# A change to a kernel

A Trainium2 kernel in Tile. Each change is traced through the code before it is run; then its result is given, and at the end why.

## The inputs

From the reference program:

~~~python
D_MODEL = 1024
BATCH = 1
SEQ = 512
DEPTH = 2
HEAD_DIM = 64
DIL_PAIRS = ((128, 1), (512, 4), (2048, 16))
N_DIL_GROUPS = len(DIL_PAIRS)
DIL_HEADS_PER_GROUP = 4
DIL_HEADS = N_DIL_GROUPS * DIL_HEADS_PER_GROUP
SB_HEADS = 4
DIL_WIDTH = DIL_HEADS * HEAD_DIM
SB_WIDTH = SB_HEADS * HEAD_DIM
DIL_OUT_WIDTH = DIL_HEADS_PER_GROUP * HEAD_DIM
N_BRANCHES = 2
IN_COLS = 3 * DIL_WIDTH + 3 * SB_WIDTH + N_BRANCHES * D_MODEL
D_FF = 2816
CONV_WIDTH = 3
ROPE_THETA = 500000.0
ROPE_DIM = HEAD_DIM // 4
Q_BLOCK = 128
NORM_EPS = 1e-5
MAX_POS_OFFSET = 4096
MASK_VALUE = -1e30
kernel_name = "hybrid_dilated_stickbreaking_convffn"
_drawn_inputs = setup_inputs
def setup_inputs(seed: int = 0) -> dict:
    key = jax.random.key(seed)
    ks = jax.random.split(key, 16)
    f32 = jnp.float32
    nrm = lambda k, shape, s: jax.random.normal(k, shape, f32) * s
    x = jax.random.normal(ks[0], (BATCH, SEQ, D_MODEL), f32)
    offset = jax.random.randint(ks[1], (BATCH, 1), 0, MAX_POS_OFFSET, dtype=jnp.int32)
    positions = offset + jnp.arange(SEQ, dtype=jnp.int32)[None, :]
    return {
        "x": x,
        "positions": positions,
        "norm_mix": 1.0 + nrm(ks[2], (DEPTH, D_MODEL), 0.05),
        "w_in": nrm(ks[3], (DEPTH, D_MODEL, IN_COLS), D_MODEL ** -0.5),
        "b_gate": nrm(ks[4], (DEPTH, N_BRANCHES * D_MODEL), 0.1),
        "w_proj_a": nrm(ks[5], (DEPTH, DIL_OUT_WIDTH, D_MODEL), DIL_OUT_WIDTH ** -0.5),
        "w_proj_b": nrm(ks[6], (DEPTH, SB_WIDTH, D_MODEL), SB_WIDTH ** -0.5),
        "w_out": nrm(ks[7], (DEPTH, D_MODEL, D_MODEL), D_MODEL ** -0.5),
        "norm_ffn": 1.0 + nrm(ks[8], (DEPTH, D_MODEL), 0.05),
        "w_up": nrm(ks[9], (DEPTH, D_MODEL, 2 * D_FF), D_MODEL ** -0.5),
        "conv_w": nrm(ks[10], (DEPTH, CONV_WIDTH, D_FF), CONV_WIDTH ** -0.5),
        "conv_b": nrm(ks[11], (DEPTH, D_FF), 0.02),
        "w_down": nrm(ks[12], (DEPTH, D_FF, D_MODEL), D_FF ** -0.5),
        "norm_final": 1.0 + nrm(ks[13], (D_MODEL,), 0.05),
    }
def setup_inputs(seed=0):
    import zlib
    import numpy as np
    out = dict(_drawn_inputs(seed))
    spreads = {}
    factors = {'b_gate': 2.758, 'conv_b': 4.159}
    for name, (base, spread) in spreads.items():
        noise = np.random.default_rng([zlib.crc32(name.encode()), seed]).standard_normal(out[name].shape)
        drawn = base * np.exp(spread * noise) if base else spread * noise
        out[name] = __import__('jax').numpy.asarray(drawn.astype(out[name].dtype))
    for name, factor in factors.items():
        out[name] = (out[name] * factor).astype(out[name].dtype)
    return out
~~~

## The kernel

This version passes the check below.

~~~python
import math
from contextlib import ExitStack, nullcontext
import numpy as np
import concourse.bass as bass
import concourse.tile as tile
from concourse import mybir
from concourse._compat import with_exitstack
F32 = mybir.dt.float32
F32R = mybir.dt.float32r
BF16 = mybir.dt.bfloat16
I32 = mybir.dt.int32
AF = mybir.ActivationFunctionType
ALU = mybir.AluOpType
AX = mybir.AxisListType
PSUM = bass.MemoryType.PSUM
L = 2
T = 512
D = 1024
KD = 8
FF = 2816
MF = 22
EPS = 1e-5
NEG = -1e30
GROUPS = (4, 4, 4, 4, 3, 3)
ND = 3
V_CHUNKS = (6, 7, 8, 11)
NRING = 12
NG = 13
NVT = 6
NB = 32
NRAW = 5
H = (slice(0, 256), slice(256, 512))
LNEXP = "natural_log_exp_and_others"
MIX_ORDER = (("gate", 0), ("gate", 1), ("gate", 2), ("p", 0), ("gate", 3), ("p", 1), ("p", 2), ("p", 3))
CONVS = {0: (0, 1), 1: (2, 3, 4)}
RB_K = 3
SB_K = 3
SB_K0 = 5
SS_M, RB_M = 1, 7
NV = 120
MAGIC = 12582912.0
PI_LO = 3.1415925
C_ID, C_M0, C_M2, C_TRI, C_STR, C_INV, C_SGN = 0, 128, 384, 512, 640, 768, 769
C_N = 770
SHUF = [i + 8 if i % 16 < 8 else i - 8 for i in range(32)]
def ffn_order():
    out, prev, g0 = [], None, 0
    for n in GROUPS:
        for i in range(n):
            out.append(("up", g0, n, g0 + i))
            if prev:
                out += [("dn", *prev, c) for c in range(4 * i // n, 4 * (i + 1) // n)]
        prev, g0 = (g0, n), g0 + n
    return out + [("dn", *prev, c) for c in range(2)]
def weight_plan():
    plan = []
    c256 = lambda c: [(256 * c, 256 * c + 256)]
    for c in (9, 10, 11, 6, 0, 3, 7, 1, 4, 8, 2, 5):
        plan.append(("in", range(KD), c256(c)))
    for what, mp in MIX_ORDER:
        if what == "gate":
            plan.append(("in", range(KD), c256(12 + mp)))
            plan.append(("in", range(KD), c256(16 + mp)))
        else:
            plan.append(("p", range(4), c256(mp)))
    for c in range(4):
        plan.append(("out", range(KD), c256(c)))
    for what, g0, n, c in ffn_order():
        if what == "up":
            plan.append(("up", range(KD), [(128 * c, 128 * c + 128), (FF + 128 * c, FF + 128 * c + 128)]))
        elif g0 + n < MF:
            plan.append(("dn", range(g0, g0 + n), c256(c)))
        else:
            plan.append(("dn", range(g0, g0 + n), [(512 * c, 512 * c + 512)]))
    return plan
def plan_cols(p):
    return len(p[1]) * sum(b - a for a, b in p[2])
def shape_constants():
    c = np.zeros((128, C_N), np.float32)
    p = np.arange(128)[:, None]
    f = np.arange(128)[None, :]
    c[:, C_ID:C_ID + 128] = p == f
    c[:, C_M0:C_M0 + 128] = np.where(f >= p, 0.0, NEG)
    c[:, C_M0 + 128:C_M0 + 256] = np.where(f <= p, 0.0, NEG)
    c[:, C_M2:C_M2 + 128] = np.where((f <= p) & (p % 4 == f % 4), 0.0, NEG)
    c[:, C_TRI:C_TRI + 128] = np.where(p >= f, -1.0, 0.0)
    c[:, C_STR:C_STR + 128] = np.where(p < f, 0.0, NEG)
    inv = [float.fromhex(h) for h in ("0x1.0p+0", "0x1.8d275ep-3", "0x1.34119p-5", "0x1.ddee9cp-8",
                                      "0x1.72ba44p-10", "0x1.1f91fp-12", "0x1.be2188p-15", "0x1.5a0f4ep-17")]
    for r in range(128):
        c[r, C_INV] = inv[r % 8]
        c[r, C_SGN] = -1.0 if r % 16 < 8 else 1.0
    return c
@with_exitstack
def trunk(ctx: ExitStack, tc: tile.TileContext, xt_d, pos_d, cst_d, vec_d, w_d, out_d):
    nc = tc.nc
    V, S, G, PE = nc.vector, nc.scalar, nc.gpsimd, nc.tensor
    one = ctx.enter_context(tc.tile_pool(name="one", bufs=1))
    wp = ctx.enter_context(tc.tile_pool(name="wp", bufs=3))
    sp = ctx.enter_context(tc.tile_pool(name="sp", bufs=1))
    tp = ctx.enter_context(tc.tile_pool(name="tp", bufs=2))
    dp = ctx.enter_context(tc.tile_pool(name="dp", bufs=1, space=bass.MemoryType.DRAM))
    pa = ctx.enter_context(tc.tile_pool(name="pa", bufs=4, space=PSUM))
    pt = ctx.enter_context(tc.tile_pool(name="pt", bufs=4, space=PSUM))
    cnt = [0]
    def nm(s):
        cnt[0] += 1
        return f"{s}_{cnt[0]}"
    def slot(name, dt=F32):
        return sp.tile([128, 512], dt, tag="g", name=nm(name), bufs=NG)
    def vslot(name, dt=F32):
        return sp.tile([128, 512], dt, tag="v", name=nm(name), bufs=NVT)
    def vslot_r(name):
        return vslot(name, F32R)
    def bslot(name, dt=F32):
        return sp.tile([128, 512], dt, tag="b", name=nm(name), bufs=NB)
    def bslot_r(name):
        return bslot(name, F32R)
    def scratch(name, dt=F32):
        return temp(name, dt, bufs=4, tag="S")
    def temp(name, dt=F32, bufs=None, shape=(128, 512), tag=None):
        return tp.tile(list(shape), dt, tag=tag or name, name=nm(name), bufs=bufs)
    def acc():
        return pa.tile([128, 512], F32, tag="acc", name=nm("acc"))
    def att(name):
        return pt.tile([128, 512], F32, tag="att", name=nm(name))
    cst = one.tile([128, C_N], F32, name="cst")
    vec = one.tile([128, L * NV + 8], F32, name="vec")
    nc.scalar.dma_start(vec, vec_d)
    pre = S.preload_act_table_set(LNEXP)
    x_dram = dp.tile([128, KD, T], F32, name="x_dram")
    def x_tiles():
        return [sp.tile([128, 2, T], F32, tag="x", name=nm("x"), bufs=4) for _ in range(4)]
    xp = x_tiles()
    x = [xp[k // 2][:, k % 2] for k in range(KD)]
    nc.sync.dma_start(xp[0][:, 0], xt_d[:, 0])
    ident = cst[:, C_ID:C_ID + 128]
    ones = one.tile([128, 128], F32, name="ones")
    V.memset(ones, 1.0)
    eps_t = one.tile([128, 1], F32, name="eps_t")
    V.memset(eps_t, EPS)
    half_pi = one.tile([128, 1], F32, name="half_pi")
    V.memset(half_pi, math.pi / 2)
    Ct = one.tile([128, T], F32, name="Ct")
    St = one.tile([128, T], F32, name="St")
    def rope_tables(after):
        pf = temp("pf", tag="s1")
        V.tensor_copy(pf[0:1], pos[0:1])
        ps = att("pos")
        PE.matmul(ps, ones[0:1], pf[0:1], start=True, stop=True)
        ang = temp("t1", tag="s1")
        V.tensor_scalar(ang, ps, cst[:, C_INV:C_INV + 1], None, op0=ALU.mult)
        kf = temp("t2", tag="ss")
        V.tensor_scalar(kf, ang, 1.0 / (2 * math.pi), MAGIC, op0=ALU.mult, op1=ALU.add)
        V.tensor_scalar(kf, kf, -MAGIC, None, op0=ALU.add)
        c1 = 6.28125
        c2 = float(np.float32(np.round((2 * math.pi - c1) * 2.0 ** 20) / 2.0 ** 20))
        c3 = 2 * math.pi - c1 - c2
        for c in (c1, c2, c3):
            V.scalar_tensor_tensor(ang, kf, -c, ang, op0=ALU.mult, op1=ALU.add)
        V.tensor_scalar(ang, ang, PI_LO, -PI_LO, op0=ALU.min, op1=ALU.max)
        with tc.issue_after(after):
            S.activation(St, ang, AF.Sin)
        V.tensor_scalar(St, St, cst[:, C_SGN:C_SGN + 1], None, op0=ALU.mult)
        ab = temp("t3", tag="ss")
        S.activation(ab, ang, AF.Abs)
        return preload(S.activation(Ct, ab, AF.Sin, bias=half_pi, scale=-1.0))
    def nat(ap):
        return ap.rearrange("p (i r) -> p r i", r=4)
    def per(ap):
        return ap.rearrange("p (r i) -> p r i", r=4)
    def norm_split(k, gcol, st):
        h, lo = bslot_r("xh"), bslot_r("xl")
        g = vec[:, gcol + k:gcol + k + 1]
        S.activation(h, x[k], AF.Copy, scale=g)
        V.scalar_tensor_tensor(lo, x[k], g, h.bitcast(F32), op0=ALU.mult, op1=ALU.subtract)
        st["x", k] = (h, lo)
    def slot_r(name):
        return slot(name, F32R)
    def sq_sum(k, st):
        a = st.setdefault("a", [])
        if k < 2:
            a.append(scratch("sqa"))
            S.activation(a[k], x[k], AF.Square)
        else:
            q = temp("sq", tag="ta")
            S.activation(q, x[k], AF.Square)
            (V if k % 2 else G).tensor_tensor(a[k % 2], a[k % 2], q, ALU.add)
    def preload(after):
        with tc.issue_after(after.ins):
            return S.preload_act_table_set(LNEXP)
    def r_cols(sums, n, pre):
        ps = att("ss")
        for c in range(n):
            for i, a in enumerate(sums):
                PE.matmul(ps[:, c:c + 1], a[:, 128 * c:128 * c + 128], ones[:, 0:1], start=i == 0, stop=i == len(sums) - 1)
        v, y, t = (temp(w, shape=(128, 8))[:, :n] for w in ("nv", "ny", "nt"))
        V.tensor_scalar(v, ps[:, :n], 1.0 / D, EPS, op0=ALU.mult, op1=ALU.add)
        with tc.issue_after(pre.ins):
            S.activation(y, v, AF.Ln)
        S.activation(y, y, AF.Exp, scale=-0.5)
        V.scalar_tensor_tensor(t, y, -0.5, v, op0=ALU.mult, op1=ALU.mult)
        V.tensor_tensor(t, t, y, ALU.mult)
        V.scalar_tensor_tensor(y, t, 1.5, y, op0=ALU.add, op1=ALU.mult)
        return y
    last_row = [None]
    def r_rows(y, n):
        rp = att("rb")
        for b in range(n):
            last_row[0] = PE.transpose(rp[:, 128 * b:128 * b + 128], y[:, b:b + 1].to_broadcast([128, 128]), ident)
        return rp
    def rsq(st, pre):
        y = r_cols(st["a"], 4, pre)
        r = one.tile([128, T], F32, tag="rbc", name=nm("rbc"), bufs=1)
        rbc = S.activation(r, r_rows(y, 4), AF.Copy)
        return r, y, rbc
    wpos = [0]
    plan = weight_plan()
    offs = np.cumsum([0] + [plan_cols(p) for p in plan])
    def wraw(what, between=None):
        l, i = divmod(wpos[0], len(plan))
        wpos[0] += 1
        assert plan[i][0] == what
        n, out = plan_cols(plan[i]), []
        for c in range(0, n, 1024):
            e = min(n, c + 1024)
            raw = wp.tile([128, 1024], F32, tag="raw", name=nm("raw"), bufs=NRAW)
            o = int(offs[i]) + c
            if between and c == 0:
                nc.sync.dma_start(raw[:, :512], w_d[l, :, o:o + 512])
                between()
                nc.sync.dma_start(raw[:, 512:], w_d[l, :, o + 512:o + 1024])
            else:
                nc.sync.dma_start(raw[:, :e - c], w_d[l, :, o:o + e - c])
            out += [raw[:, a:min(a + 512, e - c)] for a in range(0, e - c, 512)]
        return out, len(plan[i][1])
    def wsplit(src, n=512):
        hi = wp.tile([128, 512], F32R, tag="w", name=nm("hi"), bufs=NRING)
        lo = wp.tile([128, 512], F32R, tag="w", name=nm("lo"), bufs=NRING)
        S.activation(hi[:, :n], src, AF.Copy)
        V.tensor_tensor(lo[:, :n], src, hi[:, :n].bitcast(F32), ALU.subtract)
        return hi, lo
    def wchunk(what, raw=None):
        raw, nk = raw or wraw(what)
        parts = [wsplit(a, a.shape[1]) for a in raw]
        def get(m, k):
            i = m * nk + k
            return [t[:, i % 4 * 128:i % 4 * 128 + 128] for t in parts[i // 4]]
        get.rows = lambda k: [t[:, k % 2 * 256:k % 2 * 256 + 256] for t in parts[k // 2]]
        return get
    def proj(ps, w, xs, m, k0=0, cols=slice(0, T), after=None):
        n = len(xs)
        ps = ps[:, cols]
        for k in range(n):
            h, lo = xs[k][0][:, cols], xs[k][1][:, cols]
            a, b = w(m, k0 + k)
            with tc.issue_after(after[0]) if after and k >= after[1] else nullcontext():
                PE.matmul(ps, a, h, start=k == 0, stop=False)
                PE.matmul(ps, a, lo, start=False, stop=False)
                last = PE.matmul(ps, b, h, start=False, stop=k == n - 1)
        return last
    def split(src, mk, name):
        h, lo = mk(name + "h"), mk(name + "l")
        S.activation(h, src, AF.Copy)
        V.tensor_tensor(lo, src, h.bitcast(F32), ALU.subtract)
        return h, lo
    def vproj(w, hv, perm, mk, rt=None):
        vv = []
        for half in range(2):
            ps = acc().rearrange("p (b c) -> p b c", b=2)
            vt = mk("v").rearrange("p (b c) -> p b c", b=2)
            for b2 in range(2):
                b = 2 * half + b2
                def tk(t):
                    if perm:
                        return nat(t)[:, b]
                    return t[:, b * 128:(b + 1) * 128]
                for k in range(KD):
                    h, lo = tk(hv[k][0]), tk(hv[k][1])
                    a, b_ = w.rows(k)
                    PE.matmul(ps[:, b2], h, a, start=k == 0, stop=False)
                    PE.matmul(ps[:, b2], lo, a, start=False, stop=False)
                    PE.matmul(ps[:, b2], h, b_, start=False, stop=k == KD - 1)
                S.activation(vt[:, b2], ps[:, b2], AF.Copy, scale=rt[:, b:b + 1] if rt is not None else 1.0)
            vv += [vt[:, 0], vt[:, 1]]
        return vv
    def rope(q, k, perm):
        v = nat if perm else lambda a: a
        p = per if perm else lambda a: a
        parts = [(16 * (4 * a + 2 * i + j), o[64 * j:64 * j + 16, i]) for a, o in enumerate((q, k)) for i in range(2)
                 for j in range(2)]
        o, t = temp("rot", tag="ta"), temp("t", tag="tb")
        for c, src in parts:
            nc.sync.dma_start(o[c:c + 16], src)
        V.stream_shuffle(t, o, SHUF)
        V.tensor_tensor(p(t), p(t), v(St), ALU.mult)
        V.tensor_tensor(p(o), p(o), v(Ct), ALU.mult)
        V.tensor_tensor(o, o, t, ALU.add)
        for c, dst in parts:
            nc.sync.dma_start(dst, o[c:c + 16])
    def b_ops(hk, BT, hv=None):
        def pair(n, k, src, dst, c):
            hi, lo = dst[0][:, c], dst[1][:, c]
            S.activation(hi, src, AF.Copy)
            V.tensor_tensor(lo, src, hi.bitcast(F32), ALU.subtract)
            if n:
                BT[n, k] = hi, lo
        def plain(k):
            t = bslot_r("Bh"), bslot_r("Bl")
            pair(None, k, hs[k], t, slice(0, T))
            for j in range(2):
                BT[f"{1 + k // 4}{j + 1}", k % 4] = [a[:, H[j]] for a in t]
            if hv is not None:
                hv.append(t)
        tu = [temp("T", tag="s1") for _ in range(2)]
        hs = []
        for k in range(KD):
            hs.append(hk(k))
            if hv is not None:
                plain(k)
            elif k < 4:
                if k % 2 == 0:
                    t = bslot_r("Bh"), bslot_r("Bl")
                pair("11", k, hs[k][:, H[0]], t, H[k % 2])
        q = {(i, j, k): hs[4 * i + k][:, H[j]] for i in range(2) for j in range(2) for k in range(4)}
        yield
        for n, d, a, b in (("1", (0, 0), (0, 1), (0, 0)), ("2", None, (1, 1), (0, 0)), ("3", (0, 1), (1, 1), (0, 1)),
                           ("4", None, (1, 0), None)):
            if n == "4" and hv is None:
                for k in range(4, KD):
                    plain(k)
            for k in range(4):
                if k % 2 == 0:
                    t = bslot_r("Bh"), bslot_r("Bl")
                t2 = tu[k // 2][:, H[k % 2]]
                o = q[(*d, k)] if d else t2
                G.tensor_tensor(o, q[(*a, k)], q[(*b, k)] if b else t2, ALU.subtract)
                pair(n, k, o, t, H[k % 2])
            if n in ("2", "3"):
                yield
        yield
    def sprod(ps, w, BT, n, start):
        a, b = w
        for k in range(4):
            hi, lo = BT[n, k]
            c = slice(128 * k, 128 * k + 128)
            PE.matmul(ps, a[:, c], hi, start=start and k == 0, stop=False, skip_group_check=True)
            PE.matmul(ps, a[:, c], lo, start=False, stop=False, skip_group_check=True)
            PE.matmul(ps, b[:, c], hi, start=False, stop=k == 3, skip_group_check=True)
    def strassen(raw, BT, out, v=lambda a: a):
        a11, a12, a21, a22 = raw
        X, Y, Z, W = (acc()[:, 0:256] for _ in range(4))
        S1 = temp("ss")
        s1 = temp("s1")
        p1, U2 = s1[:, H[0]], s1[:, H[1]]
        G.tensor_tensor(S1, a21, a22, ALU.add)
        sprod(X, wsplit(a11), BT, "11", True)
        S.activation(p1, X, AF.Copy)
        G.tensor_tensor(a21, a11, a21, ALU.subtract)
        V.tensor_tensor(a11, S1, a11, ALU.subtract)
        sprod(Y, wsplit(a11), BT, "2", True)
        V.tensor_tensor(U2, Y, p1, ALU.add)
        sprod(Z, wsplit(S1), BT, "1", True)
        V.tensor_tensor(p1, Z, U2, ALU.add)
        sprod(W, wsplit(a21), BT, "3", True)
        V.tensor_tensor(out(1, 1), v(W), v(p1), ALU.add)
        sprod(X, wsplit(a12), BT, "21", False)
        S.activation(out(0, 0), v(X), AF.Copy)
        G.tensor_tensor(a11, a12, a11, ALU.subtract)
        sprod(Z, wsplit(a11), BT, "22", False)
        V.tensor_tensor(out(0, 1), v(Z), v(U2), ALU.add)
        sprod(W, wsplit(a22), BT, "4", False)
        V.tensor_tensor(out(1, 0), v(W), v(U2), ALU.add)
    def bc(ap, n):
        return ap[:, None, :].to_broadcast([128, n, ap.shape[1]])
    def dil_unit(q, k, vv, us, kbs, mask, mst, dst, num):
        nu, nb = len(us), len(kbs) // len(us)
        W, n = nb * 128, 2 * nu
        u0 = us[0]
        nps = att("num").rearrange("p (n t) -> p n t", n=4)
        pTs = []
        pss = [att("qk") for _ in range(2)]
        for i in range(n):
            u, k0 = us[i // 2], kbs[i // 2 * nb] * 128
            for j in range(2):
                rows = slice(64 * j, 64 * j + 64)
                PE.matmul(pss[j][:, i * W:(i + 1) * W], q[rows, i % 2, u * 128:(u + 1) * 128], k[rows, i % 2, k0:k0 + W],
                          start=True, stop=True)
        for j in range(2):
            sc = scratch("sc")
            scv = sc[:, :n * W].rearrange("p (n w) -> p n w", n=n)
            V.scalar_tensor_tensor(scv, pss[j][:, :n * W].rearrange("p (n w) -> p n w", n=n), 0.125, bc(mask, n),
                                   op0=ALU.mult, op1=ALU.add)
            mj = mst[:, u0:u0 + nu, j::2]
            V.tensor_reduce(mj, scv.rearrange("p (a i) w -> p a i w", i=2), AX.X, ALU.max)
            ng = temp("ng", shape=(128, 4))
            V.tensor_scalar(ng[:, :n].rearrange("p (a i) -> p a i", i=2), mj, -1.0, None, op0=ALU.mult)
            ptp = att("pt").rearrange("p (n t) -> p n t", n=4)
            for i in range(n):
                S.activation(scv[:, i], scv[:, i], AF.Exp, bias=ng[:, i:i + 1],
                             accum_out=dst[:, us[i // 2], 2 * (i % 2) + j:2 * (i % 2) + j + 1])
                for b in range(nb):
                    PE.transpose(ptp[:, i * nb + b], scv[:, i, b * 128:(b + 1) * 128], ident)
            pT = temp("pT", shape=(128, 514), bufs=3, tag="au")[:, 0:512].rearrange("p (n t) -> p n t", n=4)
            S.activation(pT[:, :n * nb], ptp[:, :n * nb], AF.Copy)
            pTs.append(pT)
        for i in range(n):
            for b in range(nb):
                for j in range(2):
                    h = 2 * (i % 2) + j
                    PE.matmul(nps[64 * j:64 * j + 64, i], vv[kbs[i // 2 * nb + b]][:, h * 64:(h + 1) * 64],
                              pTs[j][:, i * nb + b], start=b == 0, stop=b == nb - 1, skip_group_check=True)
        for pr in range(2):
            S.activation(num[pr][:, u0 * 128:(u0 + nu) * 128].rearrange("p (a t) -> p a t", a=nu), nps[:, pr:n:2],
                         AF.Copy)
    def sb_pair(q, k, vv, pr):
        pv = att("pv")
        R = [None, None]
        Rs = [None, None]
        for i in (3, 2, 1, 0):
            n = T - 128 * i
            zs = []
            for j in range(2):
                r0 = 64 * j
                z = att("z")[:, :n]
                PE.matmul(z, k[pr][r0:r0 + 64, i * 128:(i + 1) * 128], q[pr][r0:r0 + 64, i * 128:], start=True,
                          stop=False, skip_group_check=True)
                zs.append(z)
            for j in range(2):
                PE.matmul(zs[j][:, :128], id_b, str_b, start=False, stop=False, skip_group_check=True)
            As = []
            for j in range(2):
                z = zs[j]
                e = temp("e", tag="ta")[:, :n]
                S.activation(e, z, AF.Abs)
                S.activation(e, e, AF.Exp, scale=-1.0)
                S.activation(e, e, AF.Ln, bias=1.0)
                s = scratch("sp")[:, :n]
                V.scalar_tensor_tensor(s, z, 0.0, e, op0=ALU.max, op1=ALU.add)
                sh, sl = slot_r("sh")[:, :n], slot_r("sl")[:, :n]
                S.activation(sh, s, AF.Copy)
                V.tensor_tensor(sl, s, sh.bitcast(F32), ALU.subtract)
                PE.matmul(z, tri, sh, start=False, stop=False, skip_group_check=True)
                PE.matmul(z, tri, sl, start=False, stop=i == 3, skip_group_check=True)
                if i < 3:
                    rh, rl = R[j]
                    PE.matmul(z[:, 128:], neg1, rh, start=False, stop=False, skip_group_check=True)
                    PE.matmul(z[:, 128:], neg1, rl, start=False, stop=True, skip_group_check=True)
                a = temp("A", tag="tb")[:, :n]
                S.activation(a, z, AF.Exp)
                As.append(a)
                if i == 3:
                    R[j] = (sh, sl)
                elif i:
                    G.tensor_tensor(s[:, 128:], s[:, 128:], Rs[j], ALU.add)
                    rh = temp("rh", F32R, shape=(128, 514), bufs=3, tag="au")[:, :n]
                    rl = slot_r("rl")[:, :n]
                    S.activation(rh, s, AF.Copy)
                    V.tensor_tensor(rl, s, rh.bitcast(F32), ALU.subtract)
                    R[j] = (rh, rl)
                Rs[j] = s
            for j in range(2):
                h = 2 * pr + j
                PE.matmul(pv[64 * j:64 * j + 64, i * 128:], vv[i][:, h * 64:(h + 1) * 64], As[j],
                          start=i == 3, stop=i == 0, skip_group_check=True)
        return split(pv, slot_r, "yb")
    vcol = lambda l: l * NV
    st = {}
    first = wraw("in", lambda: nc.sync.dma_start(xp[0][:, 1], xt_d[:, 1]))
    for k in range(2, KD, 2):
        nc.sync.dma_start(xp[k // 2], xt_d[:, k:k + 2])
    nc.sync.dma_start(cst, cst_d)
    pos = temp("pos", I32, tag="ss")
    nc.sync.dma_start(pos[0:1], pos_d)
    for k in range(KD):
        norm_split(k, vcol(0), st)
        sq_sum(k, st)
    tri = one.tile([128, 128], F32R, name="tri")
    V.tensor_copy(tri, cst[:, C_TRI:C_TRI + 128])
    neg1 = one.tile([128, 128], F32R, name="neg1")
    V.tensor_scalar(neg1, ones, -1.0, None, op0=ALU.mult)
    id_b = one.tile([128, 128], BF16, name="id_b")
    V.tensor_copy(id_b, ident)
    str_b = one.tile([128, 128], BF16, name="str_b")
    V.tensor_copy(str_b, cst[:, C_STR:C_STR + 128])
    def final_out(j, y):
        rp = r_rows(y, 2)[:, 0:256]
        for i in range(4):
            o = slot("o").rearrange("p (k t) -> p k t", k=2)
            V.tensor_tensor(o, xp[i][:, :, H[j]], rp[:, None, :].to_broadcast([128, 2, 256]), ALU.mult)
            (nc.sync if i % 2 else nc.scalar).dma_start(out_d[:, 2 * i:2 * i + 2, H[j]], o)
    for l in range(L):
        b0 = vcol(l)
        c_ffn, c_bg, c_cw, c_cb = b0 + 8, b0 + 16, b0 + 32, b0 + 98
        xs = [st["x", k] for k in range(KD)]
        r, rt, rbc = rsq(st, pre)
        def sb_qk(sc, late):
            nonlocal first
            w = wchunk("in", first)
            first = None
            o = []
            for m in range(2):
                ps = acc()
                proj(ps, w, xs, m, after=(last_row[0].ins, 0 if m else SB_K if l else SB_K0) if late else None)
                t = slot("sbq")
                V.scalar_tensor_tensor(t, ps, sc, r, op0=ALU.mult, op1=ALU.mult)
                o.append(t)
            return o
        q = sb_qk(0.125, False)
        kk = sb_qk(1.0, True)
        if l == 0:
            rope_tables(rbc.ins)
        vv = vproj(wchunk("in"), xs, False, vslot, rt)
        yb = [sb_pair(q, kk, vv, pr) for pr in range(2)]
        def hx(k):
            V.scalar_tensor_tensor(x[k], x[k], vec[:, b0 + k:b0 + k + 1], r, op0=ALU.mult, op1=ALU.mult)
            return x[k]
        BT, hv = {}, []
        for _ in b_ops(hx, BT, hv):
            pass
        gv, gqk = {}, {}
        def group_v(g):
            gv[g] = vproj(wchunk("in"), hv, g > 0, vslot)
        def group_qk(g, i):
            perm = g > 0
            o = sp.tile([128, 2, T], F32, tag="x", name=nm("qk"), bufs=4)
            if perm:
                strassen(wraw("in")[0], BT, lambda i, j: per(o[:, i])[:, :, 64 * j:64 * j + 64], nat)
            else:
                strassen(wraw("in")[0], BT, lambda i, j: o[:, i, H[j]])
            gqk[g, i] = o
            if i:
                rope(gqk[g, 0], o, perm)
        mst, dst = ([temp(f"{n}{g}", shape=(128, 4, 4)) for g in range(3)] for n in ("mst", "dst"))
        num = [[slot("num") for _ in range(2)] for _ in range(3)]
        tri_m = cst[:, C_M0 + 128:C_M0 + 256]
        def units(g, us):
            a = (gqk[g, 0], gqk[g, 1], gv[g])
            o = (mst[g], dst[g], num[g])
            if g:
                dil_unit(*a, us, us, cst[:, C_M2:C_M2 + 128] if g == 2 else tri_m, *o)
            else:
                for u in us:
                    dil_unit(*a, (u,), (u - 1, u) if u else (0,), cst[:, C_M0:C_M0 + 256] if u else tri_m, *o)
        group_v(0)
        group_qk(0, 0)
        group_qk(0, 1)
        for g in range(3):
            if g < 2:
                group_v(g + 1)
            units(g, (0, 1))
            if g < 2:
                group_qk(g + 1, 0)
            units(g, (2, 3))
            if g < 2:
                group_qk(g + 1, 1)
        ml = temp("ml", shape=(128, 3, 2, 16))
        for g in range(3):
            dflat, mflat = dst[g].rearrange("p a b -> p (a b)"), mst[g].rearrange("p a b -> p (a b)")
            ld = temp("ld", shape=(128, 16))
            S.activation(ld, dflat, AF.Ln)
            V.tensor_copy(ml[:, g, 0], mflat)
            V.tensor_tensor(ml[:, g, 1], mflat, ld, ALU.add)
        m0 = temp("m0", shape=(128, 4, 2, 4))
        for j in range(2):
            V.tensor_copy(m0[:, :, j], ml[:, 0, j].rearrange("p (b h) -> p b h", b=4))
        ps = att("tr0")
        for b in range(4):
            PE.transpose(ps[0:8, b * 128:(b + 1) * 128], m0[:, b].rearrange("p a b -> p (a b)"), ident)
        rows = scratch("rows")
        V.tensor_copy(per(rows[0:8]), nat(ps[0:8]))
        ps = att("tr1")
        for u in range(4):
            PE.transpose(ps[:, u * 8:(u + 1) * 8], rows[0:8, u * 128:(u + 1) * 128], ident[0:8, 0:8])
        for j in range(2):
            V.tensor_copy(ml[:, 0, j].rearrange("p (b h) -> p b h", b=4),
                          ps[:, :32].rearrange("p (b j h) -> p b j h", b=4, j=2)[:, :, j])
        mx = temp("mx", shape=(128, 16))
        V.tensor_tensor(mx, ml[:, 0, 1], ml[:, 1, 1], ALU.max)
        V.tensor_tensor(mx, mx, ml[:, 2, 1], ALU.max)
        ex = temp("ex", shape=(128, 3, 2, 16))
        mxb = mx[:, None, :].to_broadcast([128, 6, 16])
        V.tensor_tensor(ex.rearrange("p g j n -> p (g j) n"), ml.rearrange("p g j n -> p (g j) n"), mxb, ALU.subtract)
        last_exp = S.activation(ex, ex, AF.Exp)
        sm = temp("sm", shape=(128, 16))
        V.tensor_tensor(sm, ex[:, 0, 1], ex[:, 1, 1], ALU.add)
        V.tensor_tensor(sm, sm, ex[:, 2, 1], ALU.add)
        V.reciprocal(sm, sm)
        V.tensor_tensor(ex[:, :, 0], ex[:, :, 0], sm[:, None, :].to_broadcast([128, 3, 16]), ALU.mult)
        uu = {}
        for pr in range(2):
            for g in (1, 2, 0):
                e = scratch("uu")
                u4 = ex[:, g, 0].rearrange("p (u h) -> p u h", h=4)[:, :, 2 * pr:2 * pr + 2]
                u4 = u4[:, :, :, None].to_broadcast([128, 4, 2, 64])
                ev = e.rearrange("p (u h c) -> p u h c", u=4, h=2)
                if g == 2:
                    S.activation(ev, u4, AF.Copy)
                else:
                    V.tensor_copy(ev, u4)
                uu[g, pr] = e
        ya = []
        for pr in range(2):
            a = slot("ya")
            for g in (1, 2, 0):
                ps = att("ub")
                for u in range(4):
                    PE.transpose(ps[:, u * 128:(u + 1) * 128], uu[g, pr][:, u * 128:(u + 1) * 128], ident)
                n = num[g][pr]
                if g == 1:
                    V.tensor_tensor(a, ps, n, ALU.mult)
                else:
                    t = temp("t0", tag="ta")
                    if g == 2:
                        V.tensor_tensor(t, ps, n, ALU.mult)
                        V.tensor_tensor(a, a, t, ALU.add)
                    else:
                        V.tensor_tensor(per(t), per(ps), nat(n), ALU.mult)
                        b_ = temp("t1", tag="tb")
                        V.tensor_tensor(nat(b_), per(a), per(t), ALU.add)
            ya.append(split(b_, slot_r, "ya"))
        gts, mixed = {}, []
        def gates(mp):
            if mp in (1, 2):
                o = [sp.tile([128, 2, T], F32, tag="x", name=nm("gp"), bufs=4) for _ in range(2)]
                gt = [o[i // 2][:, i % 2] for i in range(4)]
            else:
                gt = [(slot if mp == 3 else vslot)("gp") for _ in range(4)]
            for br in range(2):
                strassen(wraw("in")[0], BT, lambda i, j: gt[2 * br + i][:, H[j]])
                for j in range(2):
                    t = gt[2 * br + j]
                    c = c_bg + 8 * br + 2 * mp + j
                    with tc.issue_after(last_exp.ins):
                        last = S.activation(t, t, AF.Sigmoid, bias=vec[:, c:c + 1])
            gts[mp] = gt
            return last
        def merge(mp):
            w, gt = wchunk("p"), gts[mp]
            for j in range(2):
                for br, y in enumerate((ya, yb)):
                    ps = att("yp")
                    proj(ps, w, y, j, k0=2 * br)
                    V.tensor_tensor(gt[2 * br + j], ps, gt[2 * br + j], ALU.mult)
                V.tensor_tensor(gt[j], gt[j], gt[2 + j], ALU.add)
                mixed.append(split(gt[j], bslot_r, "mx"))
        for what, mp in MIX_ORDER:
            if what == "gate":
                last_act = gates(mp)
            else:
                merge(mp)
            if (what, mp) == ("gate", 2):
                xp = x_tiles()
                for i in range(4):
                    nc.sync.dma_start(xp[i], (x_dram if l else xt_d)[:, 2 * i:2 * i + 2])
                    x[2 * i:2 * i + 2] = [xp[i][:, 0], xp[i][:, 1]]
        st = {}
        pre = preload(last_act)
        for m in range(KD):
            if m % 2 == 0:
                w = wchunk("out")
            ps = acc()
            proj(ps, w, mixed, m % 2)
            V.tensor_tensor(x[m], ps, x[m], ALU.add)
            norm_split(m, c_ffn, st)
            sq_sum(m, st)
        xs = [st["x", k] for k in range(KD)]
        r, rt, rbc = rsq(st, pre)
        BT = {}
        def hk(k):
            h = (vslot if k < NVT else slot)("h")
            V.scalar_tensor_tensor(h, x[k], vec[:, c_ffn + k:c_ffn + k + 1], r, op0=ALU.mult, op1=ALU.mult)
            return h
        stage = b_ops(hk, BT)
        ups = {}
        def up(m):
            au = temp("au", shape=(128, 514), bufs=3)
            G.memset(au[:, 0:2], 0.0)
            if m < ND:
                gt = scratch("gt")
                w = wchunk("up")
                for j, (o, ps) in enumerate(((au[:, 2:514], acc()), (gt, acc()))):
                    proj(ps, w, xs, j, after=(last_row[0].ins, 0 if m else RB_K) if m + j and m < 2 else None)
                    V.tensor_tensor(o, ps, r, ALU.mult)
            else:
                gt = temp("gt", tag="tb")
                strassen(wraw("up")[0], BT, lambda i, j: gt[:, H[j]] if i else au[:, 2 + 256 * j:258 + 256 * j])
            ups[m] = au, gt
        def conv(m):
            au, gt = ups[m]
            cw = [vec[:, c_cw + 22 * j + m:c_cw + 22 * j + m + 1] for j in range(3)]
            cv = temp("cv", tag="ta")
            S.activation(cv, au[:, 2:514], AF.Identity, scale=cw[2], bias=vec[:, c_cb + m:c_cb + m + 1])
            V.scalar_tensor_tensor(cv, au[:, 1:513], cw[1], cv, op0=ALU.mult, op1=ALU.add)
            V.scalar_tensor_tensor(cv, au[:, 0:512], cw[0], cv, op0=ALU.mult, op1=ALU.add)
            last = S.activation(cv, cv, AF.Silu)
            V.tensor_tensor(gt, gt, cv, ALU.mult)
            gs[m] = split(gt, vslot_r if m % 4 == 3 else slot_r, "g")
            return last
        st, gs = {}, {}
        for what, g0, n, c in ffn_order():
            if what == "up":
                if c < ND:
                    next(stage)
                up(c)
                if c == ND - 1:
                    for _ in stage:
                        pass
                elif c >= ND:
                    for m in CONVS.get(c - ND, (c,)):
                        last_act = conv(m)
                continue
            ys = [gs[m] for m in range(g0, g0 + n)]
            if g0 + n < MF:
                w = wchunk("dn")
                for j in range(2):
                    m = 2 * c + j
                    ps = att("dn")
                    proj(ps, w, ys, j)
                    V.tensor_tensor(x[m], ps, x[m], ALU.add)
                continue
            if c == 0:
                pre = preload(last_act)
                ws = []
            ws.append(wchunk("dn"))
            if l + 1 < L:
                for m in range(4 * c, 4 * c + 4):
                    ps = att("dn")
                    proj(ps, ws[c], ys, m % 4)
                    V.tensor_tensor(x[m], ps, x[m], ALU.add)
                    if m % 2:
                        nc.scalar.dma_start(x_dram[:, m - 1:m + 1], xp[m // 2])
                    norm_split(m, vcol(l + 1), st)
                    sq_sum(m, st)
            elif c == 1:
                g = L * NV
                for j in range(2):
                    sums = []
                    for m in range(KD):
                        ps, xm = att("dn"), x[m][:, H[j]]
                        last = proj(ps, ws[m // 4], ys, m % 4, cols=H[j])
                        V.tensor_tensor(xm, ps[:, H[j]], xm, ALU.add)
                        q = (scratch("sqa") if m < 2 else temp("sq", tag="ta"))[:, 0:256]
                        S.activation(q, xm, AF.Square)
                        S.activation(xm, xm, AF.Copy, scale=vec[:, g + m:g + m + 1])
                        if m in (0, 1, KD - 1):
                            sums.append(q)
                        else:
                            (V if m % 2 else G).tensor_tensor(sums[m % 2], sums[m % 2], q, ALU.add)
                        if j and m in (SS_M, RB_M):
                            with tc.issue_after(last.ins):
                                if m == SS_M:
                                    y = r_cols(prev, 2, pre)
                                else:
                                    final_out(0, y)
                    prev = sums
                final_out(1, r_cols(sums, 2, pre))
def kernel(x, positions, norm_mix, w_in, b_gate, w_proj_a, w_proj_b, w_out, norm_ffn, w_up, conv_w, conv_b, w_down,
           norm_final):
    import concourse.bacc as _bacc
    import concourse.tile as _tile
    from concourse import mybir as _mybir
    from concourse.bass_utils import run_bass_kernel_spmd as _run
    A = np.asarray
    con = np.ascontiguousarray
    cols = lambda a: A(a).reshape(-1, 128).T
    vec = np.concatenate(
        [b for l in range(L) for b in (cols(A(norm_mix)[l]), cols(A(norm_ffn)[l]), cols(A(b_gate)[l]),
                                       cols(A(conv_w)[l]), cols(A(conv_b)[l]))] + [cols(norm_final)], axis=1)
    mats = {"in": A(w_in), "p": np.concatenate([A(w_proj_a), A(w_proj_b)], axis=1), "out": A(w_out), "up": A(w_up),
            "dn": A(w_down)}
    def chunk(name, ks, rng):
        w = mats[name].reshape(L, -1, 128, mats[name].shape[2])[:, ks.start:ks.stop]
        w = np.concatenate([w[..., a:b] for a, b in rng], axis=3)
        if name == "in" and rng[0][0] // 256 in V_CHUNKS:
            return w.transpose(0, 2, 1, 3).reshape(L, 128, -1)
        w = w.reshape(L, len(ks), 128, -1, 128)
        return w.transpose(0, 2, 3, 1, 4).reshape(L, 128, -1)
    arrays = {
        "xt": con(A(x).reshape(T, KD, 128).transpose(2, 1, 0)),
        "pos": con(A(positions).reshape(1, T)),
        "cst": shape_constants(),
        "vec": con(vec),
        "w": con(np.concatenate([chunk(*p) for p in weight_plan()], axis=2)),
    }
    nc = _bacc.Bacc("TRN2", target_bir_lowering=False, num_devices=1)
    args = [nc.dram_tensor(f"in_{n}_dram", a.shape, _mybir.dt.from_np(a.dtype), kind="ExternalInput").ap()
            for n, a in arrays.items()]
    out = nc.dram_tensor("out_0_dram", (128, KD, T), F32, kind="ExternalOutput").ap()
    with _tile.TileContext(nc, schedule_with_timeline_sim=True) as tc:
        trunk(tc, *args, out)
    r = _run(nc, [{f"in_{n}_dram": a for n, a in arrays.items()}], core_ids=[0])
    return con(r.results[0]["out_0_dram"].transpose(2, 1, 0)).reshape(1, T, D)
~~~

## The check

Each version is built for the chip and then run in the instruction-level simulator with its race detector on. The run must end, and the outputs must be finite and agree with the reference within bounds. A version can fail by a data race, a semaphore race, a deadlock, NaN or inf, wrong values, a read of memory that it has not written, or a refusal by the build. The simulator fills memory that was never written with NaN and refuses most reads of bytes that still belong to an earlier tile. Tile gives a tile its slot at its first write; tiles of one tag take their slots in the order in which the code first writes them, while other ready work may be reordered; a deadlock over slots is found when the kernel is built.

## Change 1, to the kernel above

~~~diff
--- before.py
+++ after.py
@@ -27,7 +27,7 @@
 NRING = 12
 NG = 13
 NVT = 6
-NB = 32
+NB = 30
 NRAW = 5
 H = (slice(0, 256), slice(256, 512))
 LNEXP = "natural_log_exp_and_others"
~~~

### Trace

1. The diff has one hunk: `NB = 32` becomes `NB = 30`. NB is used only in `bslot`, as `bufs=NB` for tag "b" with `[128, 512]` 4-byte tiles. The tag loses two slots of 2 KiB per partition. No shape, index, PSUM bank or instruction changes.

2. Space: SBUF use falls by 4 KiB per partition, so this cannot add a no-space refusal. What is left to test is the slot demand of tag "b".

3. Who takes "b" slots: `norm_split` (`h, lo = bslot_r("xh"), bslot_r("xl")`), `b_ops` (`bslot_r("Bh"), bslot_r("Bl")`), and `merge` (`split(gt[j], bslot_r, "mx")`). Layer 0 starts with `norm_split` for k = 0..7, which takes 16 tiles. With 30 slots, 14 stay free.

4. Can those 16 be given back? Their readers are the two `sb_qk` projections and `vproj(wchunk("in"), xs, ...)`. None of these needs a later "b" tile, so all 16 release once the three have run. The 30 slots then serve the mixer's `b_ops(hx, BT, hv)`.

5. Mixer `b_ops`, with `hv` a list: `plain(k)` runs for each of k = 0..7, and each call takes one Bh and one Bl. Trip k = 0 takes tiles 1 and 2, k = 3 takes 7 and 8, k = 7 takes 15 and 16. The n loop then makes a new pair at k = 0 and k = 2 for every n. Case "1" takes 17-20, "2" takes 21-24, "3" takes 25-28, "4" takes 29-32. Tiles 31 and 32 are first written by `pair("4", 2, ...)` and hold the operands ("4", 2) and ("4", 3). The `hv is None` branches add nothing here.

6. Question: are any of tiles 1-30 dead before 31 must be written? `strassen` reads "11", "2", "1", "3", "21", "22" and "4". For k < 4 a plain tile carries "11" in its left half; "12" is never read, but it shares that tile. For k >= 4 a plain tile carries "21" and "22". So each of the 16 plain tiles and 16 pair tiles is read by every `strassen` that receives this BT.

7. Those calls are `group_qk` for three groups and two values of i, then `gates` for four mp with two branches each: 14 calls. The last is `gates(3)`, branch 1. No tile among 1-30 can release until that final call has read it.

8. Could the later calls run first, with only the first call's "4" product held back? In the first call, `group_qk(0, 0)`, X, Y, Z and W are four `acc()` tiles, and tag "acc" has `bufs=4`. W is first written by the "3" product, and its last reader is `V.tensor_tensor(out(1, 0), v(W), v(U2), ALU.add)`, which comes after `sprod(W, wsplit(a22), BT, "4", False)`. That product needs ("4", 2) and ("4", 3), the contents of tiles 31 and 32.

9. X, Y and Z of the first call can be read out and freed, so the second call could get three banks at best. Its W would be the fourth live tile beside the first call's W, and no fifth bank exists. The second call therefore cannot run its "3" product. The third call's X comes later in the order of tag "acc", so it cannot overtake that W. Reordering of other ready work therefore never reaches the 14th call.

10. The cycle is closed. Tile 31's first write waits for a release among tiles 1-30. That release waits for the `strassen` of `gates(3)`. That waits for "acc" banks behind the first W, whose readout waits for tile 31. With 32 slots, tile 32 took the last free one and the chain never formed.

11. FFN `b_ops`, with `hv` None: "11" takes 4 tiles, "1", "2" and "3" take 12, `plain(4..7)` takes 8 and "4" takes 4, so 28 in all. That fits 30 after the 16 `norm_split` tiles are gone. The `mixed` tiles need 16 and come after tiles are released by the last gate. Neither place adds a failure.

12. Weighing: the mixer needs 32 tiles live together and 30 slots exist, on any schedule. No data is touched wrongly, because the waits are never satisfied and nothing reaches a run. The forecast is a deadlock over slots of tag "b" at tile 31, found when the kernel is built.

Verdict before the run: it deadlocks (chance of passing: 2 in 100).

### Result

The version deadlocked.

~~~text
DeadlockException: Deadlock detected!
Tile Bh_233_939 (needed by I-942, InstActivation from kernel.py::304) is waiting for a slot of tag 'b' of pool 'sp' (bufs=30); all of that tag's slots are held by Bh_203_844, Bh_205_849, Bh_207_854, Bh_209_859, Bh_211_864, Bh_213_869, Bh_215_874, Bh_217_879, Bh_219_883, Bh_221_891, Bh_223_899, Bh_225_907, Bh_227_915, Bh_229_923, Bh_231_931, Bl_204_845, Bl_206_850, Bl_208_855, Bl_210_860, Bl_212_865, Bl_214_870, Bl_216_875, Bl_218_880, Bl_220_884, Bl_222_892, Bl_224_900, Bl_226_908, Bl_228_916, Bl_230_924, Bl_232_932.
Tile s1_292_1227 (needed by I-1245, InstActivation from kernel.py::358) is waiting for a slot of tag 's1' of pool 'tp' (bufs=2); all of that tag's slots are held by T_202_842, s1_269_1093.
Tile acc_290_1225 (needed by I-1286, InstMatmult from kernel.py::347) is waiting for a slot of tag 'acc' of pool 'pa' (bufs=4); all of that tag's slots are held by acc_267_1091, acc_287_1222, acc_288_1223, acc_289_1224.
Tile raw_392_1806 (needed by I-1807, InstDMACopy from kernel.py::234) is waiting for a slot of tag 'raw' of pool 'wp' (bufs=5); all of that tag's slots are held by raw_309_1373, raw_310_1375, raw_346_1580, raw_347_1582, raw_391_1804.
Tile hi_313_1381 (needed by I-1383, InstActivation from kernel.py::240) is waiting for a slot of tag 'w' of pool 'wp' (bufs=12); all of that tag's slots are held by hi_282_1200, hi_299_1282, hi_301_1299, hi_303_1317, hi_305_1334, hi_311_1377, lo_283_1201, lo_300_1283, lo_302_1300, lo_304_1318, lo_306_1335, lo_312_1378.
If the tiles on a line above must be live at the same time, raise bufs= for their tag or give some of them another tag.
  line 790, in kernel: with _tile.TileContext(nc, schedule_with_timeline_sim=True) as tc:
~~~

## Trying a fix

Steps 5 to 10 found it. Bh_233_939 is tile 31; the fifteen pairs Bh_203 to Bl_232 fill bufs=30. The acc_290_1225 line is step 9's bank limit. The operands ("4", 2) and ("4", 3) need a home outside "b"; tag "v" has room through gates(3).

~~~diff
--- before.py
+++ after.py
@@ -332,5 +332,6 @@
             for k in range(4):
                 if k % 2 == 0:
-                    t = bslot_r("Bh"), bslot_r("Bl")
+                    mk = vslot_r if hv is not None and (n, k) == ("4", 2) else bslot_r
+                    t = mk("Bh"), mk("Bl")
                 t2 = tu[k // 2][:, H[k % 2]]
                 o = q[(*d, k)] if d else t2
~~~

The mixer now fits 30 "b" slots, without enlarging a tag. Of six "v" slots four remain: enough for two successive gv pairs, then gates(0)'s four tiles; FFN h comes after gates(3). In "b", sixteen mx plus seven norm pairs make 30, and the last pair follows the final mx read. FFN case "3" can wait for up(2) to release xs. The added waits on gv0 and gv2 look satisfiable by earlier code, leaving little risk. Chance of passing: 88 in 100.

The patched version passed the check.

The run confirms that one mixer pair in tag "v" lets the build and the simulated run pass with `NB = 30`; the patched version was not run on a chip. The patch cures the fault for the check and keeps the smaller tag "b". It gives up slack in "v": the third `gv` pair now waits for the first. "The acc_290_1225 line is step 9's bank limit" is incomplete: the s1_292 line is what keeps the second call's Y in its bank.

## Why change 1 failed

The rule comes from the code and the message: a slot returns only after its tile's last reader, so a tag must hold every tile that an early call needs while later calls still read the rest, if those later calls wait, directly or through another tag, for the early one. Before the change, `NB = 32` gave each of the mixer's 32 tiles a slot.

On a chip. The build stops while the instructions are being ordered, so no program exists and nothing reaches a chip.

The trace in hindsight. The forecast was right. Steps 5 to 8 and 10 decided it. Step 9 is false in one point: it leaves the second call's W without a bank by "acc" alone. The second call's Y is read only by `V.tensor_tensor(U2, Y, p1, ALU.add)`, ahead of W's first write, so Y's bank could pass to that W. By "acc" alone the block would come in a later call, since each call's W keeps its bank until its "4" product is read out.

Step 9 also left out tag "s1". The message shows the second call's s1 tile waiting behind T_202 and s1_269, so its U2 is not written and its Y keeps the bank. Both holders wait for the "4" pair that begins with tile 31, so the forecast stands.

Step 11 counts the FFN's 28 tiles only after the `norm_split` tiles are gone. The code asks for the "3" tiles before `up(2)`, when 16 and 16 make 32; `up(2)` needs no "b" tile and may run ahead. The patched version passed with 30 slots, and its patch leaves the FFN's tiles in "b", so 30 suffice there.

To carry over. When `bufs=` of a shared tag is cut, count the tiles that are live at the widest point, and check whether the readers that would release one of them wait, directly or through another tag, for the tile that finds no slot.
